# A change to a kernel

A Trainium2 kernel in raw Bass. Each change is traced through the code before it is run; then its result is given, and at the end why.

## The inputs

From the reference program:

~~~python
D_MODEL = 1024
BATCH = 1
SEQ = 1024
DEPTH = 1
DEC_BATCH = 8
DEC_SEQ = 1
PAST_LEN = 8192
PAGE_SIZE = 128
HGRN_HEADS = 4
HGRN_DK = 128
HGRN_DV = 128
HGRN_KEY_WIDTH = HGRN_HEADS * HGRN_DK
HGRN_VAL_WIDTH = HGRN_HEADS * HGRN_DV
CHUNK = 32
CONV_WIDTH = 512
CONV_K = 3
IN_WIDTH = 2 * HGRN_KEY_WIDTH + 2 * HGRN_VAL_WIDTH + 3 * CONV_WIDTH + 2 * D_MODEL
N_EXPERTS = 64
TOP_K = 8
N_GROUPS = 8
TOPK_GROUPS = 4
EXPERT_FF = 256
SHARED_FF = 256
ROUTED_SCALE = 2.5
MOE_BLOCK = 128
NORM_EPS = 1e-6
kernel_name = "hgrn2_shortconv_moe_adaln_decode_step"
_drawn_inputs = setup_inputs
def setup_inputs(seed: int = 0) -> dict:
    key = jax.random.key(seed)
    ks = jax.random.split(key, 32)
    nrm = lambda k, shape, scale: jax.random.normal(k, shape, jnp.float32) * scale
    D = D_MODEL
    return {
        "x_prompt": nrm(ks[0], (BATCH, SEQ, D), 1.0),
        "x_sample": nrm(ks[1], (DEC_BATCH, DEC_SEQ, D), 1.0),
        "state_hgrn": nrm(ks[2], (DEPTH, DEC_BATCH, HGRN_HEADS, HGRN_DK, HGRN_DV), 0.3),
        "state_conv": nrm(ks[3], (DEPTH, DEC_BATCH, CONV_K - 1, CONV_WIDTH), 1.0),
        "c_prompt": nrm(ks[4], (BATCH, D), 1.0),
        "c_sample": nrm(ks[5], (DEC_BATCH, D), 1.0),
        "w_ada": nrm(ks[6], (DEPTH, D, 6 * D), 0.5 * D ** -0.5),
        "b_ada": nrm(ks[7], (DEPTH, 6 * D), 0.02),
        "norm_mix_g": 1.0 + nrm(ks[8], (DEPTH, D), 0.02),
        "norm_ffn_g": 1.0 + nrm(ks[9], (DEPTH, D), 0.02),
        "w_in": nrm(ks[10], (DEPTH, D, IN_WIDTH), D ** -0.5),
        "lb_logits": nrm(ks[11], (DEPTH + 1, HGRN_KEY_WIDTH), 0.3),
        "hgrn_norm_g": 1.0 + nrm(ks[12], (DEPTH, HGRN_HEADS, HGRN_DV), 0.02),
        "conv_w": nrm(ks[13], (DEPTH, CONV_K, CONV_WIDTH), CONV_K ** -0.5),
        "conv_b": nrm(ks[14], (DEPTH, CONV_WIDTH), 0.02),
        "w_out_hgrn": nrm(ks[15], (DEPTH, HGRN_VAL_WIDTH, D), HGRN_VAL_WIDTH ** -0.5),
        "w_out_conv": nrm(ks[16], (DEPTH, CONV_WIDTH, D), CONV_WIDTH ** -0.5),
        "w_o": nrm(ks[17], (DEPTH, D, D), D ** -0.5),
        "w_router": nrm(ks[18], (DEPTH, D, N_EXPERTS), D ** -0.5),
        "router_bias": nrm(ks[19], (DEPTH, N_EXPERTS), 0.01),
        "w_exp_gate": nrm(ks[20], (DEPTH, N_EXPERTS, D, EXPERT_FF), D ** -0.5),
        "w_exp_up": nrm(ks[21], (DEPTH, N_EXPERTS, D, EXPERT_FF), D ** -0.5),
        "w_exp_down": nrm(ks[22], (DEPTH, N_EXPERTS, EXPERT_FF, D), EXPERT_FF ** -0.5),
        "w_sh_gate": nrm(ks[23], (DEPTH, D, SHARED_FF), D ** -0.5),
        "w_sh_up": nrm(ks[24], (DEPTH, D, SHARED_FF), D ** -0.5),
        "w_sh_down": nrm(ks[25], (DEPTH, SHARED_FF, D), SHARED_FF ** -0.5),
        "final_norm_g": 1.0 + nrm(ks[26], (D,), 0.02),
    }
def setup_inputs(seed=0):
    import zlib
    import numpy as np
    out = dict(_drawn_inputs(seed))
    spreads = {}
    factors = {'hgrn_norm_g': 6.661, 'conv_b': 5.257, 'final_norm_g': 2.766}
    for name, (base, spread) in spreads.items():
        noise = np.random.default_rng([zlib.crc32(name.encode()), seed]).standard_normal(out[name].shape)
        drawn = base * np.exp(spread * noise) if base else spread * noise
        out[name] = __import__('jax').numpy.asarray(drawn.astype(out[name].dtype))
    for name, factor in factors.items():
        out[name] = (out[name] * factor).astype(out[name].dtype)
    return out
~~~

## The kernel

This version passes the check below. Parts that the changes do not touch are left out, as marked.

~~~python
from contextlib import ExitStack
import numpy as np
import concourse.bass as bass
from concourse import mybir
ALU = mybir.AluOpType
ACT = mybir.ActivationFunctionType
AX = mybir.AxisListType
F32 = mybir.dt.float32
BF16 = mybir.dt.bfloat16
I32 = mybir.dt.int32
U32 = mybir.dt.uint32
P = 128
D = 1024
KD = D // P
T = 1024
NS = 8
TT = T + NS
TILES = T // P + 1
PIECE = TT // 3
PIECES = TT // PIECE
H = 4
HK = 128
W = 512
CH = W // P
CHUNK = 32
CPG = P // CHUNK
GROUPS = T // P
E = 64
EG = 8
FF = 256
# ... lines 31 to 40 left out
RING = 4
# ... lines 42 to 44 left out
class Steps:
    def __init__(self, eng, sem):
        self.eng, self.sem, self.n, self.shift = eng, sem, 0, 0
    def run(self, ins):
        ins.then_inc(self.sem, 1)
        self.n += 1
    def settle(self):
        self.eng.wait_ge(self.sem, self.shift + self.n)
# ... lines 53 to 55 left out
    def enter(self, i, per):
        self.at, self.per = self.n, per
        self.shift = i * per
    def leave(self, times):
        assert self.n - self.at == self.per, (self.n - self.at, self.per)
        self.shift = 0
        self.n = self.at + self.per * times
def layer(nc, a, o):
    with ExitStack() as top:
        stage = top.enter_context(ExitStack())
        held = []
        def sem(name):
            held.append(stage.enter_context(nc.semaphore(name)))
            return held[-1]
# ... lines 70 to 75 left out
            held.clear()
            stage.close()
        def sb(name, shape, dt=F32, ctx=top):
# ... lines 79 to 84 stand in the diff
        ident = sb("ident", [P, P])
        eps = sb("eps", [P, 1])
        hT = sb("hT", [P, KD, TT])
# ... lines 88 to 91 left out
        w_in = a["w_in"].rearrange("l (k p) n -> p (l k) n", p=P)
        NPAR = KD + 2 * CH + H + 3 * CH + CH
        par = sb("par", [P, NPAR])
        with ExitStack() as c1:
# ... lines 96 to 118 left out
            with nc.Block() as block:
# ... lines 120 to 145 left out
                def _(act):
# ... lines 147 to 163 left out
                    for k in range(KD):
                        act.wait_ge(xT_ps, 2 * k + 1)
                        act.activation(hT[:, k, 0:512], banks[2 + (2 * k) % 4][:], ACT.Identity,
                                       scale=modT[:, KD + k, NS:NS + 1], bias=modT[:, k, NS:NS + 1]).then_inc(hT_ok, 1)
# ... lines 168 to 212 left out
                def _(dve):
# ... lines 214 to 248 left out
                    s.link(dve.tensor_tensor(hT[:, :, T:], hT[:, :, T:], modT[:, 0:KD, 0:NS], ALU.add))
                    for n in range(4, NADA):
                        cond(n)
        with ExitStack() as c2:
            qT = sb("qT", [P, CH, TT], ctx=c2)
            gT = sb("gT", [P, CH, TT], ctx=c2)
            bT = sb("bT", [P, CH, TT], ctx=c2)
            with ExitStack() as c3:
                fT = sb("fT", [P, CH, TT], ctx=c3)
                cvT = sb("cvT", [P, CH, TT], ctx=c3)
                vv = sb("vv", [P, TILES, W], ctx=c3)
                with ExitStack() as c4:
# ... lines 261 to 271 stand in the diff
            wexp = sb("wexp", [P, RING, KD + 4, 512], ctx=c5)
            posm = sb("posm", [P, E + 1, TILES], ctx=c5)
            table = sb("table", [1, ITEMS + AHEAD, 2], I32, ctx=c5)
# ... lines 275 to 280 left out
            routing(nc, a, sb, sem, banks, hT, xe_d, acc_d, posm, table, total, tok, idle, iota, wexp, slot_in)
            next_stage()
            experts(nc, a, sb, sem, banks, ident, xe_d, acc_d, posm, table, total, tok, idle, iota, wexp, slot_in)
        next_stage()
        final(nc, a, o, sb, sem, eps, mod_d, x2_d, acc_d)
def project_in(nc, a, ctx, sb, sem, banks, w_in, hT, qT, fT, gT, bT, cvT, vv):
    U = 2 * P
# ... lines 288 to 295 left out
    PER = 2 * CH // 2 * PIECES
# ... lines 297 to 299 left out
    with nc.Block() as block:
# ... lines 301 to 338 left out
        def _(act):
# ... lines 340 to 349 left out
            for r in range(VPER):
                act.wait_ge(ps_full, 2 * PER + r + 1)
                j, t = divmod(r, TILES)
                m = rows_of(t)
                act.activation(vv[0:m, t, j * U:(j + 1) * U], banks[r % NB][0:m, 0:U], ACT.Copy).then_inc(ps_read, 1)
# ... lines 355 to 357 left out
            for c in range(CH):
                for n in range(PIECES):
                    r = c * PIECES + n
                    act.wait_ge(ps_full, 5 * PER + VPER + r + 1)
                    if r >= 2:
                        act.wait_ge(tmp_used, r - 1)
                    act.activation(tmp[:, r % 2, :], banks[r % NB][:, 0:PIECE], ACT.Copy).then_inc(tmp_ok, 1)
                    act.wait_ge(tmp_ok, r + 1)
                    act.sem_inc(ps_read, 1)
        @block.vector
        def _(dve):
            for r in range(PER):
                c, n = divmod(r, PIECES)
# ... lines 371 to 382 stand in the diff
        omlb = tile("omlb", [P, H])
# ... lines 384 to 401 stand in the diff
                 "mk_o mk_oc mk_f mk_const").split()
        (lb_ok, ln_ok, cum_ok, exp_ok, rest_ok, exe_ok, qk_ok, kend_ok, kT_ps, kR_ok, att_ps, am_ok, v_ok,
         U_ps, S_ok, o_ps, o_ok, f_ok, const_ok) = (sem(n) for n in names)
        dve2, pool2 = sem("dve2"), sem("pool2")
# ... lines 406 to 417 stand in the diff
                pool.memset(reset[:], 1.0).then_inc(pool2, 1)
                pool.memset(onesm[:], 1.0).then_inc(const_ok, 1)
                pool.memset(causal[:], 1).then_inc(pool2, 1)
                pool.wait_ge(pool2, 2)
                pool.memset(reset[:].rearrange("p (c t) -> p c t", t=CHUNK)[:, :, 0:1], 0.0).then_inc(const_ok, 1)
                pool.affine_select(out=causal[:], in_=causal[:], compare_op=ALU.is_ge, fill=0.0, base=0,
                                   pattern=[[0, H], [1, P]], channel_multiplier=-1).then_inc(pool2, 1)
                for c in range(1, CPG):
                    pool.wait_ge(pool2, 2 + c)
                    v = causal[:, :, c * CHUNK:(c + 1) * CHUNK]
                    pool.affine_select(out=v, in_=v, compare_op=ALU.is_ge, fill=0.0, base=-c * CHUNK,
                                       pattern=[[0, H], [0, CHUNK]], channel_multiplier=1).then_inc(pool2, 1)
# ... lines 430 to 455 stand in the diff
                l0, l1 = par[:, O_LB:O_LB + H], par[:, O_LB + H:O_LB + 2 * H]
                s.link(dve.tensor_tensor(lbt[:, 2, :], l0, l1, ALU.max))
                s.run(dve.tensor_tensor(lbt[:, 0, :], l0, lbt[:, 2, :], ALU.subtract))
                s.run(dve.tensor_tensor(lbt[:, 1, :], l1, lbt[:, 2, :], ALU.subtract))
                s.settle()
                dve.sem_inc(lb_ok, 1)
# ... lines 462 to 464 left out
                s.link(dve.tensor_tensor(lb[:], lbt[:, 0, :], lbt[:, 3, :], ALU.mult))
                s.link(dve.tensor_scalar(omlb[:], lb[:], -1.0, 1.0, ALU.mult, ALU.add))
                for h in range(H):
# ... lines 468 to 557 stand in the diff
                sp.wait_ge(st_out, 16)
        chunks.close()
        tile = lambda name, shape, dt=F32: sb(name, shape, dt, ctx)
        conv = tile("conv", [P, T])
        sin = tile("sin", [P, 2, W])
        snew = tile("snew", [P, 2, W])
        stmp = tile("stmp", [P, W])
        sel = tile("sel", [NS, NS, P])
        ks = tile("ks", [P, H, NS])
        cst = tile("cst", [NS * 2, W])
        cstT = tile("cstT", [P, CH, NS * 2])
# ... lines 569 to 574 left out
        sq = tile("sq", [P, 2, PIECE])
        sd = tile("sd", [P, 2, PIECE])
        state_in = a["state_hgrn"].rearrange("l b h d v -> d (l b) h v")
        state_out = o["hgrn_sample"].rearrange("l b h d v -> d (l b) h v")
        in_s, out_s = (in0, in1), (out0, out1)
        norm_items = [(h, n) for h in range(H) for n in range(PIECES)]
        with nc.Block() as block:
            @block.sync
            def _(sp):
                sp.dma_start(cst[:], a["state_conv"].rearrange("l b j w -> (l b j) w")).then_inc(cs_in, 16)
                sp.dma_start(o["conv_sample"][:, :, 0, :], a["state_conv"][:, :, 1, :]).then_inc(co_out, 16)
                for b in range(NS):
                    if b >= 2:
# ... lines 588 to 593 stand in the diff
                sp.wait_ge(co_out, 48)
            @block.gpsimd
            def _(pool):
                pool.memset(sel[:], 0.0).then_inc(sel0, 1)
                pool.wait_ge(sel0, 1)
# ... lines 599 to 607 stand in the diff
            def _(pe):
                pe.wait_ge(sel_ok, 1)
                def value_rows(b):
                    if b >= 2:
# ... lines 612 to 617 stand in the diff
                    last = pe.transpose(banks[3][:, c * 2 * NS:(c + 1) * 2 * NS], cst[:, c * P:(c + 1) * P],
                                        ident[0:2 * NS, 0:2 * NS])
                last.then_inc(cT_ps, 1)
                for c in range(CH):
                    last = pe.transpose(banks[4][0:NS + 2, c * P:(c + 1) * P], cvT[:, c, T - 2:TT], ident[:])
                last.then_inc(u_ps, 1)
# ... lines 624 to 635 stand in the diff
                    pe.matmul(banks[5 + r % 2][:, 0:PIECE], onesm[:], sq[:, r % 2, :], start=True, stop=True).then_inc(ss_ps, 1)
            @block.scalar
            def _(act):
                act.wait_ge(cT_ps, 1)
# ... lines 640 to 653 stand in the diff
                    act.activation(sd[:, r % 2, :], banks[5 + r % 2][:, 0:PIECE], ACT.Sqrt, scale=1.0 / HK,
                                   bias=eps[:, 0:1]).then_inc(sd2_ok, 1)
            @block.vector
            def _(dve):
                s = Steps(dve, dve3)
                s.link(dve.tensor_scalar(ks[:], fT[:, :, T:], -1.0, 1.0, ALU.mult, ALU.add))
                for b in range(NS):
                    dve.wait_ge(in_s[b % 2], 16 * (b // 2 + 1))
                    if b >= 2:
                        dve.wait_ge(out_s[b % 2], 16 * (b // 2))
# ... lines 664 to 672 left out
                    dve.tensor_tensor(snew[:, b % 2], snew[:, b % 2], stmp[:], ALU.add).then_inc(new_ok, 1)
                    dve.wait_ge(new_ok, b + 1)
                dve.wait_ge(cT_ok, 1)
                for c in range(CH):
# ... lines 677 to 691 left out
                    s.link(dve.tensor_tensor(bT[:, c, T:], bT[:, c, T:], stmp[:, 0:NS], ALU.mult))
                for r, (h, n) in enumerate(norm_items):
                    at = slice(n * PIECE, (n + 1) * PIECE)
                    dve.wait_ge(sd2_ok, r + 1)
                    s.link(dve.reciprocal(sd[:, r % 2, :], sd[:, r % 2, :]))
                    s.link(dve.scalar_tensor_tensor(out=sd[:, r % 2, :], in0=sd[:, r % 2, :],
# ... lines 698 to 777 stand in the diff
            return sb(name, shape, dt, ctx)
        wo = tile("wo", [P, KD, D])
# ... lines 780 to 788 left out
        wo_in, cond_in, _, mm, x2_ok, sq_ok, sd_ok, h2_ok, _, tp, ev, a_ok = (sem("s4" + n) for n in names)
# ... lines 790 to 792 left out
        with nc.Block() as block:
            @block.sync
            def _(sp):
                sp.dma_start(wo[:], a["w_o"].rearrange("l (k p) n -> p (l k) n", p=P)).then_inc(wo_in, 16)
                for j, m in enumerate((2, 4, 3)):
                    sp.dma_start(cond[:, j, :], mod_d[NS:NS + 1, m * D:(m + 1) * D].to_broadcast([P, D])).then_inc(cond_in, 16)
                    sp.dma_start(cond_s[:, j, :], mod_d[0:NS, m * D:(m + 1) * D]).then_inc(cond_in, 16)
                sp.dma_start(gff[:], a["norm_ffn_g"].to_broadcast([P, D])).then_inc(cond_in, 16)
# ... lines 801 to 861 left out
            def _(dve):
# ... lines 863 to 867 left out
                for t in range(TILES):
# ... lines 869 to 874 left out
                    for half in range(2):
                        at = slice(512 * half, 512 * half + 512)
# ... lines 877 to 886 left out
def routing(nc, a, sb, sem, banks, hT, xe_d, acc_d, posm, table, total, tok, idle, iota, wexp, slot_in):
    with ExitStack() as ctx:
        def tile(name, shape, dt=F32):
            return sb(name, shape, dt, ctx)
# ... lines 891 to 930 left out
        with nc.Block() as block:
# ... lines 932 to 957 left out
            def _(pool):
# ... lines 959 to 983 left out
                for r, (f, n) in enumerate(pieces):
                    pool.wait_ge(g_ok, 2 * r + 2)
                    at = hs[:, f, n * PIECE:(n + 1) * PIECE]
# ... lines 987 to 989 left out
            def _(pe):
                pe.wait_ge(w_ok, 16)
                for t in range(TILES):
                    r = rows_of(t)
                    bank, at = (0, t * E) if t < 5 else (1, (t - 5) * E)
# ... lines 995 to 999 left out
                for r, (f, n) in enumerate(pieces):
                    toks = slice(n * PIECE, (n + 1) * PIECE)
# ... lines 1002 to 1139 left out
        def tile(name, shape, dt=F32):
            return sb(name, shape, dt, ctx)
# ... lines 1142 to 1146 left out
        hT = tile("hTe", [P, FF // P, P])
# ... lines 1148 to 1158 left out
        passed = sem("s6passed")
# ... lines 1160 to 1163 left out
        def blocks(eng, body, enter=None, leave=None):
# ... lines 1165 to 1377 left out
        def tile(name, shape, dt=F32):
            return sb(name, shape, dt, ctx)
# ... lines 1380 to 1453 left out
    for name, shape in _OUTS:
# ... lines 1455 to 1458 left out
~~~

## The check

Each version is built for the chip and then run in the instruction-level simulator with its race detector on. The run must end, and the outputs must be finite and agree with the reference within bounds. A version can fail by a data race, a semaphore race, a deadlock, NaN or inf, wrong values, a read of memory that it has not written, or a refusal by the build. The simulator fills memory that was never written with NaN and refuses most reads of bytes that still belong to an earlier tile.

## Change 1, to the kernel above

~~~diff
--- before.py
+++ after.py
@@ -79,6 +79,7 @@
             return ctx.enter_context(nc.sbuf_tensor(name, shape, dt))
         banks = [top.enter_context(nc.psum_tensor(f"bank{i}", [P, 512], F32)) for i in range(8)]
         mod_d = nc.dram_tensor("mod_d", [NS + 1, 6 * D], F32).ap()
+        gates_d = nc.dram_tensor("gates_d", [2 * KD, P, TT], F32).ap()
         x2_d = nc.dram_tensor("x2_d", [TT, D], F32).ap()
         xe_d = nc.dram_tensor("xe_d", [ROWS, XW], F32).ap()
         acc_d = nc.dram_tensor("acc_d", [ROWS, D], F32).ap()
@@ -261,11 +262,11 @@
                     next_stage()
                     project_in(nc, a, c4, sb, sem, banks, w_in, hT, qT, fT, gT, bT, cvT, vv)
                 next_stage()
-                token_mixers(nc, a, o, sb, sem, banks, par, ident, eps, qT, fT, gT, bT, cvT, vv,
+                token_mixers(nc, a, o, sb, sem, banks, par, ident, eps, w_in, gates_d, hT, qT, fT, gT, bT, cvT, vv,
                              (O_LB, O_HG, O_CW, O_CB))
             mT = sb("mT", [P, KD, TT], ctx=c2)
             next_stage()
-            merge(nc, a, sb, sem, banks, w_in, hT, qT, bT, mT)
+            merge(nc, a, sb, sem, banks, gates_d, qT, bT, mT)
             next_stage()
             output_and_norm(nc, a, sb, sem, banks, ident, eps, mod_d, x2_d, xe_d, x_rows, mT, hT)
         with ExitStack() as c5:
@@ -371,12 +372,38 @@
                 dve.wait_ge(tmp_ok, r + 1)
                 at = cvT[:, c, n * PIECE:(n + 1) * PIECE]
                 dve.tensor_tensor(at, at, tmp[:, r % 2, :], ALU.mult).then_inc(tmp_used, 1)
-def token_mixers(nc, a, o, sb, sem, banks, par, ident, eps, qT, fT, gT, bT, cvT, vv, offsets):
+def token_mixers(nc, a, o, sb, sem, banks, par, ident, eps, w_in, gates_d, hT, qT, fT, gT, bT, cvT, vv, offsets):
     O_LB, O_HG, O_CW, O_CB = offsets
+    GA = 7 * W
     with ExitStack() as ctx:
-        def tile(name, shape, dt=F32):
-            return sb(name, shape, dt, ctx)
-        onesm = tile("onesm", [P, P])
+        onesm = sb("onesm", [P, P], ctx=ctx)
+        wg = [sb(f"wg{j}", [P, KD, P], ctx=ctx) for j in range(2)]
+        gst = sb("gst", [P, PIECES, PIECE], ctx=ctx)
+        wg_in = [sem("wg_in0"), sem("wg_in1")]
+        gate_ps, gate_read, gate_free = sem("gate_ps"), sem("gate_read"), sem("gate_free")
+        gate_out = [sem(f"gate_out{n}") for n in range(PIECES)]
+        def gate_product(pe, tile, j, n):
+            if n == 0:
+                pe.wait_ge(wg_in[j], 16 * (tile // 2) + 16)
+            pe.wait_ge(gate_read, tile * PIECES + n + 1)
+            for k in range(KD):
+                last = pe.matmul(banks[7][:, 0:PIECE], wg[j][:, k, :], hT[:, k, n * PIECE:(n + 1) * PIECE],
+                                 start=(k == 0), stop=(k == KD - 1))
+            last.then_inc(gate_ps, 1)
+        def load_gate(sp, tile, j):
+            sp.dma_start(wg[j][:], w_in[:, :, bass.ds(tile * P + GA, P)]).then_inc(wg_in[j], 16)
+        def take_gate(act, tile, n):
+            act.wait_ge(gate_ps, tile * PIECES + n + 1)
+            act.wait_ge(gate_free, tile * PIECES + n + 1)
+            act.activation(gst[:, n, :], banks[7][:, 0:PIECE], ACT.Copy).then_inc(gate_read, 1)
+        def store_gate(pool, tile):
+            for n in range(PIECES):
+                pool.wait_ge(gate_read, tile * PIECES + n + 2)
+                pool.dma_start(gates_d[bass.ds(tile, 1), :, n * PIECE:(n + 1) * PIECE].rearrange("a p t -> p (a t)"),
+                               gst[:, n, :]).then_inc(gate_out[n], 16)
+            for n in range(PIECES):
+                pool.wait_ge(gate_out[n], tile * 16 + 16)
+                pool.sem_inc(gate_free, 1)
         chunks = ExitStack()
         tile = lambda name, shape, dt=F32: sb(name, shape, dt, chunks)
         lb = tile("lb", [P, H])
@@ -384,18 +411,19 @@
         lbt = tile("lbt", [P, 4, H])
         reset = tile("reset", [P, W])
         causal = tile("causal", [P, H, P], I32)
-        lnf = tile("lnf", [P, 2, W])
-        cum = tile("cum", [P, 2, W])
+        lnf = tile("lnf", [P, W])
+        cum = tile("cum", [P, W])
         ex = tile("ex", [P, 2, W])
-        exi = tile("exi", [P, 2, W])
-        exe = tile("exe", [P, 2, W])
+        exi = tile("exi", [P, W])
+        exe = tile("exe", [P, W])
         rest = lnf
         kk = tile("kk", [P, W])
         qin = tile("qin", [P, 2, W])
-        kin = tile("kin", [P, 2, W])
+        kin = tile("kin", [P, W])
         kend = tile("kend", [P, 2, W])
         kendR = tile("kendR", [P, W])
-        vst = tile("vst", [P, 2, W])
+        vst = tile("vst", [P, W])
+        vblk = tile("vblk", [P, H, CPG, HK])
         attm = tile("attm", [P, 2, W])
         S = tile("S", [P, CPG + 1, W])
         names = ("mk_lb mk_ln mk_cum mk_exp mk_rest mk_exe mk_q mk_k mk_kT mk_kR mk_att mk_am mk_v mk_U mk_S "
@@ -406,12 +434,24 @@
         st_out = sem("st_out")
         passed = sem("mk_passed")
         att_b, kT_b, o_b = banks[4], banks[5], banks[6]
+        PAIRS = GROUPS // 2
         def grp(x, g):
             return x[:, :, bass.ds(g * P, P)]
         def h3(x):
             return x.rearrange("p (h t) -> p h t", h=H)
         def slot(b, j):
             return (CPG * b + j) % (2 * CPG) if j in (0, CPG) else j
+        def groups(eng, prepare, finish, enter=None, leave=None):
+            prepare(0, 0)
+            with eng.Fori(0, PAIRS - 1) as i:
+                if enter:
+                    enter(i)
+                for b in range(2):
+                    finish(2 * i + b, b, lambda *amid: prepare(2 * i + b + 1, 1 - b, *amid))
+            if leave:
+                leave(PAIRS - 1)
+            finish(GROUPS - 2, 0, lambda *amid: prepare(GROUPS - 1, 1, *amid))
+            finish(GROUPS - 1, 1, lambda *amid: [step() for step in amid])
         with nc.Block() as block:
             @block.gpsimd
             def _(pool):
@@ -430,26 +470,41 @@
                 pool.wait_ge(pool2, 2 + CPG)
                 pool.memset(attm[:], 0.0).then_inc(const_ok, 1)
                 pool.memset(S[:, 0, :], 0.0).then_inc(const_ok, 1)
+                pool.memset(vblk[:], 0.0).then_inc(const_ok, 1)
+                pool.sem_inc(gate_read, 1)
+                pool.sem_inc(gate_free, PIECES)
+                with pool.Fori(0, GROUPS) as g:
+                    store_gate(pool, g)
             @block.scalar
             def _(act):
                 act.wait_ge(lb_ok, 1)
                 act.activation(lbt[:, 0:2, :], lbt[:, 0:2, :], ACT.Exp).then_inc(lb_ok, 1)
                 act.wait_ge(f_ok, 1)
-                with act.Fori(0, GROUPS // 2) as i:
-                    for b in range(2):
-                        g = 2 * i + b
-                        act.activation(h3(lnf[:, b]), grp(fT, g), ACT.Ln).then_inc(ln_ok, 1)
-                        act.activation(vst[:, b], vv[:, bass.ds(g, 1), :].rearrange("p a n -> p (a n)"),
-                                       ACT.Copy).then_inc(v_ok, 1)
-                        act.wait_ge(cum_ok, g + 1)
-                        act.activation(ex[:, b], cum[:, b], ACT.Exp).then_inc(exp_ok, 1)
-                        act.activation(exi[:, b], cum[:, b], ACT.Exp, scale=-1.0).then_inc(exp_ok, 1)
-                        act.wait_ge(rest_ok, g + 1)
-                        act.activation(exe[:, b], rest[:, b], ACT.Exp).then_inc(exe_ok, 1)
-                        act.wait_ge(kT_ps, g + 1)
-                        act.activation(kendR[:], kT_b[:], ACT.Copy).then_inc(kR_ok, 1)
-                        act.wait_ge(o_ps, g + 1)
-                        act.activation(grp(qT, g), h3(o_b[:]), ACT.Copy).then_inc(o_ok, 1)
+                act.wait_ge(const_ok, 5)
+                def prepare(g, b, between=None):
+                    act.activation(h3(lnf[:]), grp(fT, g), ACT.Ln).then_inc(ln_ok, 1)
+                    act.wait_ge(cum_ok, g + 1)
+                    act.activation(ex[:, b], cum[:], ACT.Exp).then_inc(exp_ok, 1)
+                    act.activation(exi[:], cum[:], ACT.Exp, scale=-1.0).then_inc(exp_ok, 1)
+                    if between:
+                        between()
+                    act.wait_ge(rest_ok, g + 1)
+                    act.activation(exe[:], rest[:], ACT.Exp).then_inc(exe_ok, 1)
+                def finish(g, b, ahead):
+                    for j in range(CPG):
+                        rows = slice(j * CHUNK, (j + 1) * CHUNK)
+                        act.activation(vblk[rows, :, j, :], vv[rows, bass.ds(g, 1), :].rearrange(
+                            "p a (h v) -> p (a h) v", h=H), ACT.Copy).then_inc(v_ok, 1)
+                    act.wait_ge(kT_ps, g + 1)
+                    act.activation(kendR[:], kT_b[:], ACT.Copy).then_inc(kR_ok, 1)
+                    act.activation(vst[:], vv[:, bass.ds(g, 1), :].rearrange("p a n -> p (a n)"),
+                                   ACT.Copy).then_inc(v_ok, 1)
+                    ahead(lambda: take_gate(act, g, 0))
+                    take_gate(act, g, 1)
+                    take_gate(act, g, 2)
+                    act.wait_ge(o_ps, g + 2)
+                    act.activation(grp(qT, g), h3(o_b[:]), ACT.Copy).then_inc(o_ok, 1)
+                groups(act, prepare, finish)
             @block.vector
             def _(dve):
                 s = Steps(dve, dve2)
@@ -468,90 +523,97 @@
                     s.run(dve.tensor_scalar(fT[:, h, :], fT[:, h, :], omlb[:, h:h + 1], lb[:, h:h + 1], ALU.mult, ALU.add))
                 s.settle()
                 dve.sem_inc(f_ok, 1)
-                dve.wait_ge(const_ok, 4)
-                with dve.Fori(0, GROUPS // 2) as i:
-                    PER = 2 * (3 + CPG * H)
-                    s.enter(i, PER)
-                    for b in range(2):
-                        g = 2 * i + b
-                        dve.wait_ge(ln_ok, g + 1)
-                        dve.tensor_tensor_scan(cum[:, b], reset[:], lnf[:, b], 0.0, ALU.mult, ALU.add).then_inc(cum_ok, 1)
-                        s.run(dve.tensor_scalar(h3(kk[:]), grp(fT, g), -1.0, 1.0, ALU.mult, ALU.add))
-                        dve.wait_ge(cum_ok, g + 1)
-                        c3 = cum[:, b].rearrange("p (c t) -> p c t", t=CHUNK)
-                        dve.tensor_tensor(rest[:, b].rearrange("p (c t) -> p c t", t=CHUNK),
-                                          c3[:, :, CHUNK - 1:CHUNK].to_broadcast([P, H * CPG, CHUNK]), c3,
-                                          ALU.subtract).then_inc(rest_ok, 1)
-                        dve.wait_ge(exp_ok, 2 * g + 2)
+                dve.wait_ge(const_ok, 5)
+                def prepare(g, b):
+                    dve.wait_ge(ln_ok, g + 1)
+                    dve.tensor_tensor_scan(cum[:], reset[:], lnf[:], 0.0, ALU.mult, ALU.add).then_inc(cum_ok, 1)
+                    s.run(dve.tensor_scalar(h3(kk[:]), grp(fT, g), -1.0, 1.0, ALU.mult, ALU.add))
+                    dve.wait_ge(cum_ok, g + 1)
+                    c3 = cum[:].rearrange("p (c t) -> p c t", t=CHUNK)
+                    dve.tensor_tensor(rest[:].rearrange("p (c t) -> p c t", t=CHUNK),
+                                      c3[:, :, CHUNK - 1:CHUNK].to_broadcast([P, H * CPG, CHUNK]), c3,
+                                      ALU.subtract).then_inc(rest_ok, 1)
+                    dve.wait_ge(exp_ok, 2 * g + 2)
+                    dve.wait_ge(o_ps, g)
+                    s.settle()
+                    s.run(dve.tensor_tensor(h3(qin[:, b]), grp(qT, g), h3(ex[:, b]), ALU.mult))
+                    s.run(dve.tensor_tensor(kin[:], kk[:], exi[:], ALU.mult))
+                    s.settle()
+                    dve.sem_inc(qk_ok, 1)
+                    dve.wait_ge(exe_ok, g + 1)
+                    dve.tensor_tensor(kend[:, b], kk[:], exe[:], ALU.mult).then_inc(kend_ok, 1)
+                    dve.wait_ge(kend_ok, g + 1)
+                def finish(g, b, ahead):
+                    dve.wait_ge(att_ps, g + 1)
+                    dve.sem_inc(passed, 1)
+                    dve.copy_predicated(attm[:, b], causal[:].rearrange("p h t -> p (h t)"),
+                                        att_b[:]).then_inc(am_ok, 1)
+                    ahead()
+                    dve.wait_ge(U_ps, g + 1)
+                    for j in range(CPG):
+                        for h in range(H):
+                            at = slice(h * HK, (h + 1) * HK)
+                            last = h * P + j * CHUNK + CHUNK - 1
+                            s.run(dve.scalar_tensor_tensor(
+                                out=S[:, slot(b, j + 1), at], in0=S[:, slot(b, j), at],
+                                scalar=ex[:, b, last:last + 1], in1=banks[h][:, j * HK:(j + 1) * HK],
+                                op0=ALU.mult, op1=ALU.add))
                         s.settle()
-                        s.run(dve.tensor_tensor(h3(qin[:, b]), grp(qT, g), h3(ex[:, b]), ALU.mult))
-                        s.run(dve.tensor_tensor(kin[:, b], kk[:], exi[:, b], ALU.mult))
-                        s.settle()
-                        dve.sem_inc(qk_ok, 1)
-                        dve.wait_ge(exe_ok, g + 1)
-                        dve.tensor_tensor(kend[:, b], kk[:], exe[:, b], ALU.mult).then_inc(kend_ok, 1)
-                        dve.wait_ge(att_ps, g + 1)
-                        dve.sem_inc(passed, 1)
-                        dve.copy_predicated(attm[:, b], causal[:].rearrange("p h t -> p (h t)"),
-                                            att_b[:]).then_inc(am_ok, 1)
-                        dve.wait_ge(U_ps, g + 1)
-                        for j in range(CPG):
-                            for h in range(H):
-                                at = slice(h * HK, (h + 1) * HK)
-                                last = h * P + j * CHUNK + CHUNK - 1
-                                s.run(dve.scalar_tensor_tensor(
-                                    out=S[:, slot(b, j + 1), at], in0=S[:, slot(b, j), at],
-                                    scalar=ex[:, b, last:last + 1], in1=banks[j][:, at], op0=ALU.mult, op1=ALU.add))
-                            s.settle()
-                            if j == CPG - 2:
-                                dve.sem_inc(S_ok, 1)
-                            if j == CPG - 1:
-                                dve.sem_inc(S_ok, 1)
-                    s.leave(GROUPS // 2)
+                        if j >= CPG - 2:
+                            dve.sem_inc(S_ok, 1)
+                groups(dve, prepare, finish, lambda i: s.enter(i, 2 * (3 + CPG * H)), s.leave)
             @block.tensor
             def _(pe):
-                for ahead in (am_ok, kR_ok, S_ok, o_ok):
-                    pe.sem_inc(ahead, 1)
-                with pe.Fori(0, GROUPS // 2) as i:
-                    for b in range(2):
-                        g = 2 * i + b
-                        pe.wait_ge(qk_ok, g + 1)
-                        pe.wait_ge(am_ok, g + 1)
-                        for h in range(H):
-                            at = slice(h * HK, (h + 1) * HK)
-                            last = pe.matmul(att_b[:, at], kin[:, b, at], qin[:, b, at], start=True, stop=True)
-                        last.then_inc(att_ps, 1)
-                        pe.wait_ge(kend_ok, g + 1)
-                        pe.wait_ge(kR_ok, g + 1)
-                        for h in range(H):
-                            at = slice(h * HK, (h + 1) * HK)
-                            last = pe.transpose(kT_b[:, at], kend[:, b, at], ident[:])
-                        last.then_inc(kT_ps, 1)
-                        pe.wait_ge(kR_ok, g + 2)
-                        pe.wait_ge(v_ok, g + 1)
-                        pe.wait_ge(S_ok, 2 * g + 1)
+                for ahead_by_one in (am_ok, kR_ok, S_ok, o_ok, o_ps):
+                    pe.sem_inc(ahead_by_one, 1)
+                def prepare(g, b):
+                    pe.wait_ge(qk_ok, g + 1)
+                    pe.wait_ge(am_ok, g + 1)
+                    for h in range(H):
+                        at = slice(h * HK, (h + 1) * HK)
+                        last = pe.matmul(att_b[:, at], kin[:, at], qin[:, b, at], start=True, stop=True)
+                    last.then_inc(att_ps, 1)
+                def finish(g, b, ahead):
+                    pe.wait_ge(kend_ok, g + 1)
+                    pe.wait_ge(kR_ok, g + 1)
+                    for h in range(H):
+                        at = slice(h * HK, (h + 1) * HK)
+                        last = pe.transpose(kT_b[:, at], kend[:, b, at], ident[:])
+                    last.then_inc(kT_ps, 1)
+                    gate_product(pe, g, b, 0)
+                    pe.wait_ge(kR_ok, g + 2)
+                    pe.wait_ge(v_ok, (CPG + 1) * g + CPG)
+                    pe.wait_ge(S_ok, 2 * g + 1)
+                    for h in range(H):
+                        last = pe.matmul(banks[h][:], kendR[:, h * HK:(h + 1) * HK],
+                                         vblk[:, h].rearrange("p j v -> p (j v)"), start=True, stop=True)
+                    last.then_inc(U_ps, 1)
+                    gate_product(pe, g, b, 1)
+                    ahead()
+                    gate_product(pe, g, b, 2)
+                    pe.wait_ge(am_ok, g + 2)
+                    pe.wait_ge(v_ok, (CPG + 1) * g + CPG + 1)
+                    pe.wait_ge(S_ok, 2 * g + 2)
+                    pe.wait_ge(o_ok, g + 1)
+                    for h in range(H):
+                        at = slice(h * HK, (h + 1) * HK)
+                        pe.matmul(o_b[:, at], vst[:, at], attm[:, b, at], start=(h == 0), stop=False,
+                                  skip_group_check=True)
+                    for h in range(H):
                         for j in range(CPG):
-                            rows = slice(j * CHUNK, (j + 1) * CHUNK)
-                            for h in range(H):
-                                at = slice(h * HK, (h + 1) * HK)
-                                last = pe.matmul(banks[j][:, at], kendR[rows, at], vst[rows, b, at],
-                                                 start=True, stop=True)
-                        last.then_inc(U_ps, 1)
-                        pe.wait_ge(am_ok, g + 2)
-                        pe.wait_ge(S_ok, 2 * g + 2)
-                        pe.wait_ge(o_ok, g + 1)
-                        for h in range(H):
-                            at = slice(h * HK, (h + 1) * HK)
-                            pe.matmul(o_b[:, at], vst[:, b, at], attm[:, b, at], start=(h == 0), stop=False,
-                                      skip_group_check=True)
-                        for h in range(H):
-                            for j in range(CPG):
-                                cols = slice(h * P + j * CHUNK, h * P + (j + 1) * CHUNK)
-                                last = pe.matmul(o_b[:, cols], S[:, slot(b, j), h * HK:(h + 1) * HK], qin[:, b, cols],
-                                                 start=False, stop=(h == H - 1 and j == CPG - 1), skip_group_check=True)
-                        last.then_inc(o_ps, 1)
+                            cols = slice(h * P + j * CHUNK, h * P + (j + 1) * CHUNK)
+                            last = pe.matmul(o_b[:, cols], S[:, slot(b, j), h * HK:(h + 1) * HK], qin[:, b, cols],
+                                             start=False, stop=(h == H - 1 and j == CPG - 1), skip_group_check=True)
+                    last.then_inc(o_ps, 1)
+                groups(pe, prepare, finish)
             @block.sync
             def _(sp):
+                for j in range(2):
+                    load_gate(sp, j, j)
+                with sp.Fori(1, PAIRS + 1) as i:
+                    for j in range(2):
+                        sp.wait_ge(gate_ps, (2 * i + j - 1) * PIECES)
+                        load_gate(sp, 2 * i + j, j)
                 sp.wait_ge(S_ok, 2 * GROUPS + 1)
                 sp.dma_start(o["hgrn_prompt"].rearrange("l b h d v -> d (l b h) v"),
                              S[:, 0, :].rearrange("p (h v) -> p h v", h=H)).then_inc(st_out, 16)
@@ -588,6 +650,9 @@
                         sp.wait_ge(new_ok, b - 1)
                     sp.dma_start(sin[:, b % 2, :].rearrange("p (h v) -> p h v", h=H),
                                  state_in[:, b]).then_inc(in_s[b % 2], 16)
+                for t in range(GROUPS + 2, 2 * GROUPS):
+                    sp.wait_ge(gate_ps, (t - 1) * PIECES)
+                    load_gate(sp, t, t % 2)
                 sp.wait_ge(u_ok, 1)
                 sp.dma_start(o["conv_prompt"].rearrange("l b j w -> (l b j) w"), cso[0:2, :]).then_inc(co_out, 16)
                 sp.dma_start(o["conv_sample"][0, :, 1, :], cso[2:, :]).then_inc(co_out, 16)
@@ -599,9 +664,13 @@
                 pool.affine_select(out=sel[:], in_=sel[:], compare_op=ALU.not_equal, fill=1.0, base=0,
                                    pattern=[[-1, NS], [0, P]], channel_multiplier=1).then_inc(sel_ok, 1)
                 for b in range(NS):
+                    if b % 2 == 0:
+                        store_gate(pool, GROUPS + b // 2)
                     pool.wait_ge(new_ok, b + 1)
                     pool.dma_start(state_out[:, b], snew[:, b % 2, :].rearrange("p (h v) -> p h v", h=H)).then_inc(
                         out_s[b % 2], 16)
+                with pool.Fori(GROUPS + NS // 2, 2 * GROUPS) as t:
+                    store_gate(pool, t)
                 for b in range(2):
                     pool.wait_ge(out_s[b], 16 * NS // 2)
             @block.tensor
@@ -612,6 +681,10 @@
                         pe.wait_ge(new_ok, b - 1)
                     pe.matmul(banks[b % 2][:], sel[:, b, :], vv[0:NS, TILES - 1, :], start=True,
                               stop=True).then_inc(vb_ps, 1)
+                gate = iter([(t, n) for t in range(GROUPS, 2 * GROUPS) for n in range(PIECES)])
+                def next_gate():
+                    t, n = next(gate)
+                    gate_product(pe, t, t % 2, n)
                 value_rows(0)
                 pe.wait_ge(cs_in, 16)
                 for c in range(CH):
@@ -624,12 +697,16 @@
                 for b in range(NS):
                     if b + 1 < NS:
                         value_rows(b + 1)
+                    next_gate()
                     pe.wait_ge(new_ok, b + 1)
                     for h in range(H):
                         last = pe.matmul(banks[2][:, h * NS + b:h * NS + b + 1], snew[:, b % 2, h * HK:(h + 1) * HK],
                                          qT[:, h, T + b:T + b + 1], start=True, stop=True)
                     last.then_inc(os_ps, 1)
+                for _ in range(GROUPS * PIECES - NS - len(norm_items)):
+                    next_gate()
                 for r, (h, n) in enumerate(norm_items):
+                    next_gate()
                     pe.wait_ge(sq_ok, r + 1)
                     if r >= 2:
                         pe.wait_ge(sd2_ok, r - 1)
@@ -640,14 +717,20 @@
                 act.activation(cstT[:].rearrange("p c n -> p (c n)"), banks[3][:, 0:CH * 2 * NS], ACT.Copy).then_inc(cT_ok, 1)
                 act.wait_ge(u_ps, 1)
                 act.activation(cso[:], banks[4][0:NS + 2, :], ACT.Copy).then_inc(u_ok, 1)
+                gate = iter([(t, n) for t in range(GROUPS, 2 * GROUPS) for n in range(PIECES)])
+                for _ in range(NS):
+                    take_gate(act, *next(gate))
                 act.wait_ge(os_ps, NS)
                 act.activation(qT[:, :, T:], banks[2][:, 0:H * NS].rearrange("p (h b) -> p h b", h=H), ACT.Copy).then_inc(os_ok, 1)
                 act.wait_ge(os_ok, 1)
+                for _ in range(GROUPS * PIECES - NS - len(norm_items)):
+                    take_gate(act, *next(gate))
                 for r, (h, n) in enumerate(norm_items):
                     at = slice(n * PIECE, (n + 1) * PIECE)
                     if r >= 2:
                         act.wait_ge(ss_ps, r - 1)
                     act.activation(sq[:, r % 2, :], qT[:, h, at], ACT.Square).then_inc(sq_ok, 1)
+                    take_gate(act, *next(gate))
                     act.wait_ge(ss_ps, r + 1)
                     if r >= 2:
                         act.wait_ge(ya_ok, r - 1)
@@ -698,80 +781,65 @@
                                                     scalar=par[:, O_HG + h:O_HG + h + 1], in1=gT[:, h, at],
                                                     op0=ALU.mult, op1=ALU.mult))
                     dve.tensor_tensor(qT[:, h, at], qT[:, h, at], sd[:, r % 2, :], ALU.mult).then_inc(ya_ok, 1)
-def merge(nc, a, sb, sem, banks, w_in, hT, yaT, ybT, mT):
-    U = 2 * P
-    GA = 7 * W
+def merge(nc, a, sb, sem, banks, gates_d, yaT, ybT, mT):
     with ExitStack() as ctx:
-        wga = [sb(f"wga{j}", [P, KD, U], ctx=ctx) for j in range(2)]
-        wgb = [sb(f"wgb{j}", [P, KD, U], ctx=ctx) for j in range(2)]
-        woa = [sb(f"woa{j}", [P, CH, U], ctx=ctx) for j in range(2)]
-        wob = [sb(f"wob{j}", [P, CH, U], ctx=ctx) for j in range(2)]
-        sa = sb("sa", [P, 2, PIECE], ctx=ctx)
-        sbb = sb("sbb", [P, 2, PIECE], ctx=ctx)
+        wo = [sb(f"wo{j}", [P, 2, CH, P], ctx=ctx) for j in range(2)]
+        gate = [sb(f"gate{j}", [P, 2, TT], ctx=ctx) for j in range(2)]
+        part = sb("part", [P, 2, 2, PIECE], ctx=ctx)
         w_ok = [sem("mg_w0"), sem("mg_w1")]
-        gates_ps, gates_ok, outs_ps, free, part = (sem(n) for n in ("mg_gp", "mg_go", "mg_op", "mg_free", "mg_part"))
-        out_a = a["w_out_hgrn"].rearrange("l (k p) n -> p (l k) n", p=P)
-        out_b = a["w_out_conv"].rearrange("l (k p) n -> p (l k) n", p=P)
-        UNITS = D // U
-        PER = 2 * PIECES
+        outs_ps, gates_ok, free, part_ok = (sem(n) for n in ("mg_op", "mg_go", "mg_free", "mg_part"))
+        out_w = [a[n].rearrange("l (k p) n -> p (l k) n", p=P) for n in ("w_out_hgrn", "w_out_conv")]
         with nc.Block() as block:
             @block.sync
             def _(sp):
-                def load(at, j):
-                    sp.dma_start(wga[j][:], w_in[:, :, bass.ds(at + GA, U)]).then_inc(w_ok[j], 16)
-                    sp.dma_start(wgb[j][:], w_in[:, :, bass.ds(at + GA + D, U)]).then_inc(w_ok[j], 16)
-                    sp.dma_start(woa[j][:], out_a[:, :, bass.ds(at, U)]).then_inc(w_ok[j], 16)
-                    sp.dma_start(wob[j][:], out_b[:, :, bass.ds(at, U)]).then_inc(w_ok[j], 16)
+                def load(t, j):
+                    for x in range(2):
+                        sp.dma_start(wo[j][:, x], out_w[x][:, :, bass.ds(t * P, P)]).then_inc(w_ok[j], 16)
+                        sp.dma_start(gate[j][:, x, :], gates_d[bass.ds(t + x * KD, 1)].rearrange(
+                            "a p t -> p (a t)")).then_inc(w_ok[j], 16)
                 for j in range(2):
-                    load(j * U, j)
-                with sp.Fori(1, UNITS // 2) as i:
+                    load(j, j)
+                with sp.Fori(1, KD // 2) as i:
                     for j in range(2):
-                        sp.wait_ge(outs_ps, (2 * i - 1 + j) * PER)
-                        load(i * (2 * U) + j * U, j)
+                        sp.wait_ge(free, (2 * i - 1 + j) * PIECES + 3)
+                        load(2 * i + j, j)
             @block.tensor
             def _(pe):
-                with pe.Fori(0, UNITS // 2) as i:
-                    for j in range(2):
-                        pe.wait_ge(w_ok[j], 64 * i + 64)
-                        for c in range(2):
-                            for n in range(PIECES):
-                                r = c * PIECES + n
-                                b = 4 * (r % 2)
-                                cols, toks = slice(c * P, (c + 1) * P), slice(n * PIECE, (n + 1) * PIECE)
-                                pe.wait_ge(free, (2 * i + j) * PER + r + 1)
-                                for w, bank in ((wga[j], b), (wgb[j], b + 1)):
-                                    for k in range(KD):
-                                        last = pe.matmul(banks[bank][:, 0:PIECE], w[:, k, cols], hT[:, k, toks],
-                                                         start=(k == 0), stop=(k == KD - 1))
-                                last.then_inc(gates_ps, 1)
-                                for w, y, bank in ((woa[j], yaT, b + 2), (wob[j], ybT, b + 3)):
-                                    for k in range(CH):
-                                        last = pe.matmul(banks[bank][:, 0:PIECE], w[:, k, cols], y[:, k, toks],
-                                                         start=(k == 0), stop=(k == CH - 1))
-                                last.then_inc(outs_ps, 1)
+                with pe.Fori(0, KD // 2) as i:
+                    for r in range(2 * PIECES):
+                        j, n = divmod(r, PIECES)
+                        toks = slice(n * PIECE, (n + 1) * PIECE)
+                        if n == 0:
+                            pe.wait_ge(w_ok[j], 64 * i + 64)
+                        pe.wait_ge(free, i * (2 * PIECES) + r + 1)
+                        for x, y in enumerate((yaT, ybT)):
+                            for k in range(CH):
+                                last = pe.matmul(banks[2 * (r % 3) + x][:, 0:PIECE], wo[j][:, x, k, :], y[:, k, toks],
+                                                 start=(k == 0), stop=(k == CH - 1))
+                        last.then_inc(outs_ps, 1)
             @block.scalar
             def _(act):
-                with act.Fori(0, UNITS) as i:
-                    for r in range(PER):
-                        b = 4 * (r % 2)
-                        act.wait_ge(gates_ps, i * PER + r + 1)
-                        act.wait_ge(free, i * PER + r + 1)
-                        act.activation(sa[:, r % 2, :], banks[b][:, 0:PIECE], ACT.Sigmoid).then_inc(gates_ok, 1)
-                        act.activation(sbb[:, r % 2, :], banks[b + 1][:, 0:PIECE], ACT.Sigmoid).then_inc(gates_ok, 1)
+                with act.Fori(0, KD // 2) as i:
+                    for j in range(2):
+                        act.wait_ge(w_ok[j], 64 * i + 64)
+                        act.activation(gate[j][:], gate[j][:], ACT.Sigmoid).then_inc(gates_ok, 1)
             @block.vector
             def _(dve):
-                dve.sem_inc(free, 2)
-                with dve.Fori(0, UNITS) as i:
-                    for r in range(PER):
-                        c, n = divmod(r, PIECES)
-                        b = 4 * (r % 2)
-                        dve.wait_ge(gates_ok, 2 * (i * PER + r) + 2)
-                        dve.wait_ge(outs_ps, i * PER + r + 1)
-                        dve.tensor_tensor(sa[:, r % 2, :], sa[:, r % 2, :], banks[b + 2][:, 0:PIECE], ALU.mult).then_inc(part, 1)
-                        dve.tensor_tensor(sbb[:, r % 2, :], sbb[:, r % 2, :], banks[b + 3][:, 0:PIECE], ALU.mult).then_inc(part, 1)
-                        dve.wait_ge(part, 2 * (i * PER + r) + 2)
-                        dve.tensor_tensor(mT[:, bass.ds(2 * i + c, 1), n * PIECE:(n + 1) * PIECE].rearrange("p a n -> p (a n)"),
-                                          sa[:, r % 2, :], sbb[:, r % 2, :], ALU.add).then_inc(free, 1)
+                dve.sem_inc(free, 3)
+                with dve.Fori(0, KD // 2) as i:
+                    for r in range(2 * PIECES):
+                        j, n = divmod(r, PIECES)
+                        toks = slice(n * PIECE, (n + 1) * PIECE)
+                        done = i * (2 * PIECES) + r
+                        if n == 0:
+                            dve.wait_ge(gates_ok, 2 * i + j + 1)
+                        dve.wait_ge(outs_ps, done + 1)
+                        for x in range(2):
+                            dve.tensor_tensor(part[:, r % 2, x, :], banks[2 * (r % 3) + x][:, 0:PIECE],
+                                              gate[j][:, x, toks], ALU.mult).then_inc(part_ok, 1)
+                        dve.wait_ge(part_ok, 2 * done + 2)
+                        dve.tensor_tensor(mT[:, bass.ds(2 * i + j, 1), toks].rearrange("p a n -> p (a n)"),
+                                          part[:, r % 2, 0, :], part[:, r % 2, 1, :], ALU.add).then_inc(free, 1)
 def output_and_norm(nc, a, sb, sem, banks, ident, eps, mod_d, x2_d, xe_d, x_rows, mT, h2T):
     with ExitStack() as ctx:
         def tile(name, shape, dt=F32):
~~~

### Trace

**1. Hunks in order.**
- New DRAM tensor `gates_d` [16, 128, 1032]. `token_mixers` and `merge` get new signatures.
- `token_mixers` head: `onesm`, `wg0/1`, `gst`, the semaphores `wg_in`, `gate_ps`, `gate_read`, `gate_free`, `gate_out`, and four gate helpers on bank 7.
- Chunk buffers: `lnf`, `cum`, `exi`, `exe`, `kin`, `vst` go single; `vblk` is new. `groups` is a software pipeline.
- Block 1: pool adds a memset of `vblk` and stores tiles 0-7. ACT, DVE and PE are reordered. U moves to `banks[h]`. SP loads tiles 0-9.
- Block 2: SP loads tiles 10-15, pool stores tiles 8-15 among the state stores, and PE and ACT run 24 gate pieces.
- `merge`: reads gates from DRAM, with new loops on banks 0-5.

**2. Space.** The printed outer tiles are ident 512, eps 4, hT 33024, par 144, three of 16512, then fT and cvT 33024 and vv 18432, which gives 134676 bytes. The new outer ones add 512 + 8192 + 4128 = 12832. The chunk tiles add 55392. The total is 202900 against about 212,800. Growth over the old code is 8224. Lines 88-91 are left out, so the total is not complete, but the printed part leaves about 10 KB. Block 2 and `merge` are smaller.

**3. Gate counters, block 1.** `gate_read` starts at 1 and `gate_free` at 3, both from pool. Product (t,n) waits `gate_read` >= 3t+n+1, exactly the previous piece taken. `take_gate` waits `gate_free` >= 3t+n+1, and piece n of tile t-1 stored gives 3+3(t-1)+n+1, the same number. The store waits 3t+n+2, this piece taken. Reloading tile t waits `gate_ps` >= 3(t-1), so tile t-2 has finished with that `wg`. The last loop trip loads tiles 8 and 9 on 21 and 24, both reached.

**4. Does DVE's step count survive the pipeline?** One trip runs two finishes (16 each) and two prepares (3 each), 38 = `2 * (3 + CPG * H)`. `s.leave(3)` then covers groups 0-5, and groups 6 and 7 run with shift 0. The assertion holds.

**5. Are the single buffers safe?** `kin` for g+1 is written after DVE waits `att_ps` >= g+1, so the reader att(g) is done. `cum` for g+1 follows `exp_ok` >= 2g+2. `lnf` for g+1 follows ACT's `kT_ps` >= g+1, which needs `kend_ok` and so exe(g). `vst` for g+1 follows `o_ps` >= g+2, with `o_ps` one ahead. `vblk` for g+1 follows `gate_ps` >= 3g+2, which PE signals after U(g); the skill's TensorE page says matmuls complete in program order. `qin[:, b]` for g follows `o_ps` >= g, which is group g-2. `ex[:, b]` is rewritten after `cum_ok` for g, behind DVE's settled group g-2.

**6. Is U right?** `kendR` is [token, dk] and `vblk[:, h]` is [token, (j v)], zero outside block j's rows, so `banks[h][:, j*HK:...]` holds chunk j. DVE reads that place. `const_ok` reaches 5 before ACT writes `vblk`. The ACT write starts at partitions 0, 32, 64 and 96. `v_ok` counts 5 per group, and PE waits 5g+4 then 5g+5.

**7. Does block 1 stall?** PE in finish(g): kT, gate 0, U, then gate 1 needs ACT to take gate 0. That sits after `cum_ok` >= g+2, which DVE gives after att(g), a product of finish(g-1). DVE also needs `o_ps` >= g+1, group g-1, done. PE then runs att(g+1) on `qk_ok` g+2, and ACT takes pieces 1 and 2 after exe. The final group runs `amid` directly. At the end `S_ok` is 17 and `gate_read` is 25. No cycle here.

**8. Block 2 piece counts.** PE does 8 in the state loop, 24-8-12 = 4 after it, and 12 with the norms; ACT matches. Bank 7 is otherwise unused in the printed PE lines. Piece (8,0) waits `gate_read` >= 25 and `wg_in[0]` >= 80, both present.

**9. Can the pool queue keep pace with the state recurrence?** Pool order is `store_gate(8)`, state 0, state 1, `store_gate(9)`, state 2, state 3, `store_gate(10)`, and so on. PE order in iteration b is `value_rows(b+1)`, gate piece number b, then `pe.wait_ge(new_ok, b + 1)`. DVE in iteration b waits `out_s[b % 2]` >= `16 * (b // 2)` before it writes `snew`.

First pass: `store_gate(8)` needs pieces 0, 1, 2. Piece 2 is issued in PE iteration 2, after `new_ok` >= 2. DVE iterations 0 and 1 have no `out_s` wait, so `new_ok` reaches 2 and tile 8 is stored. Pool then stores states 0 and 1. DVE iteration 2 (`out_s[0]` >= 16) and iteration 3 (`out_s[1]` >= 16) go on, and `new_ok` becomes 4.

**10. Second pass.** Pool is in `store_gate(9)`. Its waits are 9·3+n+2 = 29, 30, 31. `gate_read` is 25 plus pieces taken in this block, so 31 needs six pieces, numbers 0 to 5. Piece 5 is issued in PE iteration 5, behind iteration 4's `pe.wait_ge(new_ok, 5)`. The fifth increment of `new_ok` is DVE iteration 4's, since each b has one `then_inc` on it, with `dve.wait_ge(new_ok, b + 1)` right after.

DVE iteration 4 first waits `out_s[0]` >= 16·2 = 32. State 0 gave 16, and the other 16 come from state 2. State 2's DMA stands behind `store_gate(9)` on the pool queue.

**11. Does anything break that circle?** PE after piece 4 holds at `new_ok` >= 5, with `new_ok` = 4. ACT has taken piece 4 and waits `gate_ps` for piece 5; `gate_read` stays 30. Pool holds at 31. DVE holds at `out_s[0]` = 16. SP needs `new_ok` >= 5 for state 6. No other engine issues state stores or gate pieces. Lines 664-672 are left out, but they stand after the `out_s` wait, so DVE cannot reach them in iteration 4. The cycle is the same on every schedule, because each queue waits in program order.

**12. `merge`, briefly.** Reload of tile t waits `free` >= 3(t-1)+3 = 3t, and `free` is 3+3(t-1) when tile t-2 is complete. Banks `2*(r%3)+x` recur after three pieces, matching the three initial credits. `w_ok` grows 64 per pair. `gates_d[t + x*KD]` matches tiles stored from column `GA`. It would hold if reached.

**13. Weighing.** Block 1 is ordered and computes the same values. The certain fault is in block 2: pool waits for piece (9,2), PE for `new_ok` 5, DVE for state 2's store, and pool has that store behind its wait. Nothing printed would fail before it. The forecast is a deadlock in the simulated run.

Verdict before the run: it deadlocks (chance of passing: 4 in 100).

### Result

The version deadlocked.

~~~text
DeadlockException: Deadlock detected!
simulate(): machine quiescent with 40 timeline(s) still parked — deadlock:
  Core 0: DVE waits for PL, PL waits for ACT, ACT waits for PE, PE waits for DVE.
  The program has branches, so an instruction said to be still to come may never run.
  Core 0: DVE is stuck at I-2869 (EventSemaphore, just before kernel.py:751): sm_out0 (Sem167) is 16 and must be >= 32. PL I-2289 (DMACopy, kernel.py:670) wou
~~~

## Trying a fix

Steps 9 to 11 found this circle: I-2869 is DVE iteration 4 with `sm_out0` at 16 of 32, and PL's I-2289, where the message is cut, would be state 2's store behind `store_gate(9)`. Tile 9 must be stored after state 2, within the later bound of state 5.

~~~diff
--- before.py
+++ after.py
@@ -665,10 +665,10 @@
                                    pattern=[[-1, NS], [0, P]], channel_multiplier=1).then_inc(sel_ok, 1)
                 for b in range(NS):
-                    if b % 2 == 0:
-                        store_gate(pool, GROUPS + b // 2)
+                    if b % 3 == 2:
+                        store_gate(pool, GROUPS + b // 3)
                     pool.wait_ge(new_ok, b + 1)
                     pool.dma_start(state_out[:, b], snew[:, b % 2, :].rearrange("p (h v) -> p h v", h=H)).then_inc(
                         out_s[b % 2], 16)
-                with pool.Fori(GROUPS + NS // 2, 2 * GROUPS) as t:
+                with pool.Fori(GROUPS + NS // 3, 2 * GROUPS) as t:
                     store_gate(pool, t)
                 for b in range(2):
~~~

Tile 8 is stored before state 2, tile 9 before state 5, and the loop stores tiles 10 to 15. Piece (9,2) needs `new_ok` 5, hence state 2, now already issued; tile 10's takes need tile 9, stored before state 5. Counts and space stay. The remaining risk is in the tail and `merge`, not yet run, especially the reuse of `part` on the vector queue; success is still likely. Chance of passing: 85 in 100.

The patched version passed the check.

The run confirms that the ring is gone and that `merge` is right in the simulator; the patched version was not run on a chip. The patch cures the fault, giving up the placing of tiles 10 and 11 among the state stores. "Later bound of state 5" is false: by the printed waits (lines 664-672 are left out), tile 9 could follow even state 7.

## Why change 1 failed

The rule comes from the code: an engine passes its waits in program order, so a DMA that frees a buffer may not stand behind a wait that can be met only after that DMA has freed it. Before the change, Pool's state stores waited for `new_ok` alone.

A chip would hang too (not run): the Trainium skill's "Debugging Trainium Hangs" names unsatisfiable semaphore waits as a cause, and no increment outside the ring can meet these.

The trace in hindsight. Steps 9 to 11 decided it, and they hold.

Step 2 has one slip: "The new outer ones add 512 + 8192 + 4128". `onesm` stood in the old code too, so the new outer bytes are 8192 + 4128 = 12320. The total 202900 and the growth 8224 recount correctly. Step 1 is loose as well: the failing version places only tiles 8-11 among the state stores, and tiles 12-15 follow them. Of the four helpers that step 1 puts on bank 7, only `gate_product` and `take_gate` touch it. Step 2 could not close fully, since lines were left out. Step 4 is inexact where it says "covers groups 0-5, and groups 6 and 7 run with shift 0": the loop holds the finishes of groups 0-5 and the prepares of groups 1-6, so group 6 is prepared in the last trip with that trip's shift. Its count of 38 stands.

The patched version settles the doubts on space, the single buffers, block 1's pipeline and `merge`, as far as the simulator checks them. The run of the patched version showed no second fault. Moving tile 9 alone would not have been enough: tile 10's last piece stands behind `new_ok` 8, which needs the stores of states 4 and 5, and change 1 placed both behind `store_gate(10)`.

To carry over. When new work with its own waits is placed on a queue that already carries a buffer's release, such as a state store, list what those waits need and check that none of it depends, through any engine, on a release that stands later on that queue. Check this for each place where the new work is put, since the first round of the buffers needs no release and can pass.
